# A change to a kernel

A Trainium2 kernel in raw Bass. Each change is traced through the code before it is run; then its result is given, and at the end why.

## The inputs

From the reference program:

~~~python
D_MODEL = 1024
BATCH = 1
SEQ = 512
DEPTH = 1
GRID_W = 64
HEAD_DIM = 64
A_HEADS = D_MODEL // (2 * HEAD_DIM)
A_KV_HEADS = A_HEADS // 4
A_WINDOW = 128
A_BLOCK = 128
B_HEADS = D_MODEL // (2 * HEAD_DIM)
B_KH_MAX = 8
B_KW = 16
D_FF = 4 * D_MODEL
EPS = 1e-6
A_WIDTH = A_HEADS * HEAD_DIM
A_KV_WIDTH = A_KV_HEADS * HEAD_DIM
B_WIDTH = B_HEADS * HEAD_DIM
IN_WIDTH = A_WIDTH + 2 * A_KV_WIDTH + 3 * B_WIDTH + 2 * D_MODEL
DEPTH_2 = 2
N_HEADS = D_MODEL // 128
QK_NOPE_DIM = 64
QK_ROPE_DIM = 32
QK_HEAD_DIM = QK_NOPE_DIM + QK_ROPE_DIM
V_HEAD_DIM = 64
ATTN_WIDTH = N_HEADS * V_HEAD_DIM
Q_LORA_RANK = D_MODEL // 4
KV_LORA_RANK = D_MODEL // 4
ROPE_THETA = 10000.0
Q_BLOCK = 128
FOURIER_WIDTH = D_MODEL // 2
FOURIER_GROUP_DIM = 128
N_FOURIER_GROUPS = FOURIER_WIDTH // FOURIER_GROUP_DIM
N_BRANCHES = 2
NORM_EPS = 1e-6
IN_WIDTH_2 = (Q_LORA_RANK + KV_LORA_RANK + QK_ROPE_DIM + ATTN_WIDTH
            + 2 * FOURIER_WIDTH + N_BRANCHES * D_MODEL)
def setup_inputs(seed=0):
    out = dict(first_inputs(seed))
    for name, value in second_inputs(seed + 1).items():
        if name != "x":
            out[name + "_2"] = value
    return out
def setup_inputs(seed=0):
    import zlib
    import numpy as np
    out = dict(_drawn_inputs(seed))
    spreads = {}
    factors = {'norm_mix': 8.0,
     'b_gate': 8.0,
     'sink': 8.0,
     'rpb': 6.852,
     'norm_mlp': 3.139,
     'norm_final': 2.822,
     'norm_g_2': 4.31,
     'q_latent_g_2': 8.0,
     'kv_latent_g_2': 8.0,
     'w_uq_2': 3.374,
     'q_head_g_2': 8.0,
     'k_head_g_2': 8.0,
     'b_merge_2': 8.0}
    for name, (base, spread) in spreads.items():
        noise = np.random.default_rng([zlib.crc32(name.encode()), seed]).standard_normal(out[name].shape)
        drawn = base * np.exp(spread * noise) if base else spread * noise
        out[name] = __import__('jax').numpy.asarray(drawn.astype(out[name].dtype))
    for name, factor in factors.items():
        out[name] = (out[name] * factor).astype(out[name].dtype)
    return out
~~~

## The kernel

This version passes the check below. Parts that the changes do not touch are left out, as marked.

~~~python
from contextlib import ExitStack
import numpy as np
import concourse.bass as bass
from concourse import mybir
F32 = mybir.dt.float32
F32R = mybir.dt.float32r
ALU = mybir.AluOpType
ACT = mybir.ActivationFunctionType
AX_X = mybir.AxisListType.X
P = 128
SEQ = 512
D = 1024
KT = D // P
TT = SEQ // P
HEADS = 8
HD = 64
HALF = HEADS // 2
# ... lines 18 to 20 left out
QK = 96
NOPE = 64
ROPE = 32
LAT = 256
GRID_W = 64
KH, KW = 8, 16
EPS = 1e-6
MASKED = -1e30
SLAB = 2048
SCOL = 256
GB = 4
# ... lines 32 to 34 left out
TAB_PAD = 64
TAB_H = (2 * KH - 1) * GRID_W
TAB = 8192
BLOCK = KW
HANG = KW // 2
WINDOW = 2 * BLOCK
B_KEYS = (slice(0, 2), slice(1, 3), slice(2, 4), slice(3, None, -3))
B_CHUNKS = ((0, 2), (1, 3), (1, 3), (2, 4))
B_BIAS = (0, 1, 1, 2)
BIAS_ROWS = HEADS * (2 * KH - 1)
# ... lines 45 to 49 left out
QA_PIECES = 2 * HALF
QA_MORE = QA_PIECES - 2
WARM = 11
J_L, JL = 57, 28
J_END = J_L + LAYERS * JL
G_X, G_IN, G_A, G_B, G_MERGE, G_OUT, G_MLP = 0, 8, 26, 34, 42, 74, 82
G_L, GL = 146, 108
# ... lines 57 to 62 left out
LP_MERGE, LP_LAT, LP_HEAD = 0, 2 * KT, 2 * KT + 4
LP_N = LP_HEAD + 2 * QK
PASSES = ((0, 0), (0, 1), (1, 0))
FOURIER = (("dim", 0), ("dim", 1), ("seq", 0), ("dim", 2), ("seq", 1), ("dim", 3), ("seq", 2), ("turn", 0), ("seq", 3))
# ... lines 67 to 73 stand in the diff
        self.k, self.terms = k, tuple(t for t in terms if not isinstance(t[0], int))
        self.k += sum(t[0] * t[1] for t in terms if isinstance(t[0], int))
    def __add__(self, n):
        return Num(self.k + n, *self.terms)
    def __sub__(self, n):
        return self + (-n)
    def __mod__(self, m):
        assert all(per % m == 0 for _, per in self.terms)
        return self.k % m
    def __floordiv__(self, m):
        assert all(per % m == 0 for _, per in self.terms)
        return Num(self.k // m, *((r, per // m) for r, per in self.terms))
    def __mul__(self, m):
        return Num(self.k * m, *((r, per * m) for r, per in self.terms))
    def due(self):
        return self.k > 0
    def value(self):
        v = self.k
        for r, per in self.terms:
            v = r * per + v
        return v
# ... lines 95 to 98 left out
        K = Core()
        K.a, K.out = a, out
# ... lines 101 to 117 left out
def allocate(nc, ctx, K):
    def sb(name, shape, dt):
        return ctx.enter_context(nc.sbuf_tensor(name, shape, dt))
    def semaphore(name):
        return ctx.enter_context(nc.semaphore(name))
    K.lp_all = sb("lp_all", [P, LAYERS, LP_N], F32)
    K.r4 = sb("r4", [P, TT], F32)
    K.v4 = sb("v4", [P, TT], F32)
    K.d4 = sb("d4", [P, TT], F32)
    K.lat_v = sb("lat_v", [P, 2 * TT], F32)
    K.lat_d = sb("lat_d", [P, 2 * TT], F32)
    K.lat_r = sb("lat_r", [P, 2 * TT], F32)
    K.nm = sb("nm", [P, 4], F32)
    raw0 = (nc.sbuf_base + 31) // 32 * 32
    assert raw0 % 2048 == 0
    K.raw = sb("raw", [P, 2, SLAB], F32)
    K.w = sb("w", [P, 2, 2, SLAB], F32R)
    K.x = sb("x", [P, KT, SEQ], F32)
    K.gx = sb("gx", [P, 2, KT, SEQ], F32R)
    K.rstd = sb("rstd", [P, SEQ], F32)
    K.sumsq = sb("sumsq", [P, SEQ], F32)
    K.sq = sb("sq", [P, 2, SEQ], F32)
    K.t = sb("t", [P, 3, SEQ], F32)
# ... lines 141 to 145 left out
    K.ident = sb("ident", [P, P], F32)
    K.ones = sb("ones", [P, P], F32)
    K.rope = sb("rope", [P, TT, ROPE], F32)
    K.head_gain = sb("head_gain", [P, 2, 4], F32)
    K.lp = sb("lp", [P, LP_N], F32)
    K.hs = sb("hs", [P, 2, TT * HEADS], F32)
    K.hd_ = sb("hd_", [P, 2, TT * HEADS], F32)
    K.hr = sb("hr", [P, 2, TT * HEADS], F32)
    K.gains = sb("gains", [P, 4, KT], F32)
    K.norm_all = sb("norm_all", [P, LAYERS + 1, KT], F32)
    K.norm_next = sb("norm_next", [P, KT], F32)
    K.bg = sb("bg", [P, 2 * KT], F32)
    K.sink = sb("sink", [P, HEADS], F32)
    K.den = sb("den", [P, 4], F32)
    K.rden = sb("rden", [P, 4], F32)
    K.prior = sb("prior", [P, TT], F32)
    K.prior2 = sb("prior2", [P, TT], F32)
    K.zeros = sb("zeros", [P, 1], F32)
    K.spare = sb("spare", [P, 1], F32)
    K.unused = sb("unused", [P, 1], F32)
    def at(name, kb, shape, dt, start=None):
# ... lines 167 to 169 left out
    K.pt = {"L": [pt0, at("pt1_l", 0, [P, 2, TT, 2, P], F32R, raw0)]}
    K.pt["A"] = K.pt["B"] = [pt0, at("pt1", 0, [P, 2, TT, 2, P], F32R, raw0 + SLAB * 4)]
    K.hsq = at("hsq", 0, [P, 2, HEADS * QK], F32, p0)
    K.sraw = at("sraw", 0, [P, SCOL + SEQ], F32, p0)
    K.outside = at("outside", 6, [P, TAB // P], F32, p0)
    K.rt = at("rt", 6, [P, 2, 2 * P], F32, p0)
    K.qa = at("qa", 0, [P, 2, HALF, SEQ], F32R)
    K.qsa = at("qsa", 0, [P, 2, HALF, SEQ], F32R)
    K.ka = at("ka", 16, [P, 2, SEQ], F32R)
    K.ka1 = at("ka1", 0, [P, 2, SEQ], F32R, raw0)
    K.va = at("va", 20, [P, 2, TT, P], F32R)
    K.qb = at("qb", 24, [P, 2, HALF, SEQ], F32R)
    K.qsb = at("qsb", 24, [P, 2, HALF, SEQ], F32R)
    K.kvb = at("kvb", 40, [P, 2 * 2 * HALF * SEQ], F32R)
    K.kb1 = K.w[:, 0, :, :].rearrange("p h (t s) -> p h t s", t=HALF)
    n = 2 * HALF * SEQ
    K.kb = K.kvb[:, 0:n].rearrange("p (h t s) -> p h t s", h=2, t=HALF)
    K.vb = K.kvb[:, n:2 * n].rearrange("p (h t s) -> p h t s", h=2, t=TT)
    K.big = K.kvb[:, :].rearrange("p (h t s) -> p h t s", h=2, t=KT)
    K.biasa = at("biasa", 74, [P, 2, 3 * P], F32)
    K.biasb = at("biasb", 77, [P, 2, 3, KH * WINDOW], F32)
    K.sig1 = at("sig1", 74, [P, 4, SEQ], F32)
    K.sumsq_f = at("sumsq_f", 0, [P, SEQ], F32)
    K.sq_f = at("sq_f", 2, [P, 2, SEQ], F32)
    K.xin = at("xin", 24, [P, TT, D], F32)
    K.xout = at("xout", 0, [P, TT, D], F32)
    K.v = at("v", 0, [P, 2, TT, SEQ], F32R)
    K.vp = at("vp", 0, [P, TT, HEADS, 2, HD], F32R)
    K.qk = at("qk", 16, [P, 2, TT, HEADS * QK], F32)
    K.ab = at("ab", 40, [P, 2, 2, TT, SCOL], F32R)
    K.qkh = K.ab[:, :, :, :, :].rearrange("p r h t s -> p (r h t s)").rearrange(
        "p (r q h s) -> p r q h s", r=2, q=2, h=2)
    K.u = at("u", 56, [P, 2, 4, SEQ], F32R)
    K.kpe = at("kpe", 78, [P, SEQ], F32)
    K.z = at("z", 72, [P, 4, SEQ], F32)
    K.sw = at("sw", 80, [P, 2, SCOL], F32R)
    K.alt = at("alt", 82, [P, SEQ], F32R)
    K.sig2 = at("sig2", 16, [P, 4, SEQ], F32)
    K.m2 = at("m2", 24, [P, 2, KT, SEQ], F32R)
    K.halves = at("halves", 0, [P, 2, SEQ], F32, raw0 + SLAB * 4)
    K.z_low = at("z_low", 4, [P, 2, SEQ], F32, raw0 + SLAB * 4)
    K.last_halves = at("last_halves", 24, [P, 2, SEQ], F32)
    K.last_z_low = at("last_z_low", 28, [P, SEQ], F32)
    K.G = [ctx.enter_context(nc.psum_tensor(f"G{i}", [P, 512], F32)) for i in range(GB)]
    K.S = [ctx.enter_context(nc.psum_tensor(f"S{i}", [P, 512], F32)) for i in range(2)]
    K.T = [ctx.enter_context(nc.psum_tensor(f"T{i}", [P, 512], F32)) for i in range(2)]
    K.tabs = [nc.dram_tensor(f"bias_table{i}", (TAB,), F32).ap() for i in range(2)]
    K.rows = nc.dram_tensor("bias_rows", (3 * BLOCK * BIAS_ROWS * WINDOW,), F32).ap()
    K.x_in = [semaphore(f"x_in{i}") for i in range(4)]
    K.qa_in = [semaphore(f"qa_in{i}") for i in range(4)]
    K.qa_used = semaphore("qa_used")
    K.gain_full = semaphore("gain_full")
    K.gain0_ok = semaphore("gain0_ok")
    K.ident_in = semaphore("ident_in")
    K.gain_in = semaphore("gain_in")
    K.par_in = semaphore("par_in")
    K.ones_ok = semaphore("ones_ok")
    K.zero_ok = semaphore("zero_ok")
    K.tab_filled = semaphore("tab_filled")
    K.tab_in = semaphore("tab_in")
    K.w_hi = semaphore("w_hi")
    K.w_lo = semaphore("w_lo")
    K.group_in = semaphore("group_in")
    K.group_hi = semaphore("group_hi")
    K.group_lo = semaphore("group_lo")
    K.fold_ok = semaphore("fold_ok")
    K.va_full = semaphore("va_full")
    K.ka1_in = semaphore("ka1_in")
    K.ka_in = semaphore("ka_in")
    K.kb1_in = semaphore("kb1_in")
    K.kb_in = semaphore("kb_in")
    K.pt_zero = semaphore("pt_zero")
    K.tile_full = semaphore("tile_full")
    K.tile_out = semaphore("tile_out")
    K.split_hi = semaphore("split_hi")
    K.split_lo = semaphore("split_lo")
    K.s_full = semaphore("s_full")
    K.s_taken = semaphore("s_taken")
    K.sq_ok = semaphore("sq_ok")
    K.sum_ok = semaphore("sum_ok")
    K.gx_hi = semaphore("gx_hi")
    K.gx_lo = semaphore("gx_lo")
    K.stat_sqrt = semaphore("stat_sqrt")
    K.prior_ok = semaphore("prior_ok")
    K.prior_diag = semaphore("prior_diag")
    K.prior_full = semaphore("prior_full")
    K.prior_taken = semaphore("prior_taken")
    K.gain_ok = semaphore("gain_ok")
    K.next_ok = semaphore("next_ok")
    K.stat_rec = semaphore("stat_rec")
    K.stat_diag = semaphore("stat_diag")
    K.x_gain = semaphore("x_gain")
    K.x_fin = semaphore("x_fin")
    K.exp_ok = semaphore("exp_ok")
# ... lines 264 to 290 left out
    K.qk_ready = semaphore("qk_ready")
    K.pool_ok = semaphore("pool_ok")
    K.out_done = semaphore("out_done")
# ... lines 294 to 299 stand in the diff
    K.biasb_in = [semaphore(f"biasb_in{i}") for i in range(2)]
    K.rows_in = semaphore("rows_in")
def in_tiles():
# ... lines 303 to 323 left out
def in_halves(K, to, src):
    name, t = to
    q = {"qa": K.qsa, "qb": K.qsb}[name]
    for e in range(2):
        r, other = slice(e * HD, (e + 1) * HD), slice((1 - e) * HD, (2 - e) * HD)
        hi, lo = q[r, e, t, :], q[other, e, t, :]
        if name == "qb":
            hi, lo = blocks(hi)[:, ::-1, :, ::-1], blocks(lo)[:, ::-1, :, ::-1]
# ... lines 332 to 352 left out
class Heads:
# ... lines 354 to 363 left out
    def where(self, n):
        h, i = n // TT % HEADS, n % TT
        lo, hi = {"A": (max(0, i - 1), min(TT, i + 2)), "B": B_CHUNKS[i], "L": (0, TT)}[self.at(n)]
# ... lines 367 to 375 left out
    def split(self, h, q):
        return self.qk0 + 2 * h + q + 1
    def pairs(self, m):
# ... lines 379 to 388 left out
    def first(self, n):
        return 1 if self.at(n) == "A" else 0
# ... lines 391 to 398 left out
def program_sync(nc, sp, K):
    a = K.a
    def slab(j, pieces, pairs=None):
        sp.wait_ge(K.w_lo, (j - 1 + QA_MORE if (j - 3).k >= 0 else Num(HALF)).value())
        if pairs is not None:
            sp.wait_ge(K.pv_done, pairs.value())
        inc = 64 // len(pieces(K.raw[:, j % 2, :]))
        for dst, src, *n in pieces(K.raw[:, j % 2, :]):
            sp.dma_start(dst, src).then_inc(K.w_in_sem[j % 2], n[0] if n else inc)
    def columns(w, c0):
        src = w.rearrange("(k p) n -> p k n", p=P)[:, :, c0] if not isinstance(c0, int) else \
            w.rearrange("(k p) n -> p k n", p=P)[:, :, c0:c0 + SCOL]
        def pieces(raw):
            dst = raw.rearrange("p (k n) -> p k n", k=KT)
            return [(dst[:, 0:4, :], src[:, 0:4, :]), (dst[:, 4:8, :], src[:, 4:8, :])]
        return pieces
    def k_pe(w):
        src = w.rearrange("(k p) n -> p k n", p=P)[:, :, KPE0:KPE0 + P]
        def pieces(raw):
            dst = raw[:, 0:KT * P].rearrange("p (k n) -> p k n", k=KT)
            return [(dst[:, 0:4, :], src[:, 0:4, :]), (dst[:, 4:8, :], src[:, 4:8, :])]
        return pieces
    def qa_rows(i):
        src = a["w_in"][0].rearrange("(k p) n -> p k n", p=P)[:, 2 * i:2 * i + 2, QA0:KVA0]
        dst = K.raw[:, i // 2, :].rearrange("p (k n) -> p k n", k=HALF)[:, i % 2 * 2:i % 2 * 2 + 2, :]
        sp.dma_start(dst, src).then_inc(K.qa_in[i], 16)
    def pair(wa, wb, c0, permuted):
        def cols(w):
            return w[:, c0] if not isinstance(c0, int) else w[:, c0:c0 + SCOL]
        def pieces(raw):
            dst = raw.rearrange("p (k n) -> p k n", k=KT)
            second = (dst[:, HALF:KT, :], cols(wb).rearrange("(k p) n -> p k n", p=P), 32)
# ... lines 431 to 450 left out
    for l in range(LAYERS + 1):
        sp.dma_start(K.norm_all[:, l, :], by_feature(a["norm_g_2"][min(l, LAYERS - 1)]),
                     allow_slow_non_contiguous=True).then_inc(K.par_in, 16)
    for l in range(LAYERS):
# ... lines 455 to 461 left out
        for q, g in enumerate((a["q_head_g_2"], a["k_head_g_2"])):
            sp.dma_start(K.head_gain[0:NOPE, q, l:l + 1], g[l][0:NOPE].rearrange("(k p) -> p k", p=NOPE),
                         allow_slow_non_contiguous=True).then_inc(K.par_in, 16)
# ... lines 465 to 486 left out
    def bias_rows(h):
        for v in range(3):
            src = bass.AP(K.rows.tensor, (v * 2 * BLOCK * BIAS_ROWS + h * (2 * KH - 1)) * BLOCK,
# ... lines 490 to 536 left out
    for i in range(4):
# ... lines 538 to 540 left out
        slab(Num(J_MERGE + 3 * i + 2), pair(a["w_proj_a"][0], a["w_proj_b"][0], i * SCOL, True))
    for i in range(4):
        slab(Num(J_OUT + i), columns(a["w_out"][0], i * SCOL))
    sp.wait_ge(K.split_lo, H_MERGE + KT)
    sp.dma_start(K.sraw[:, 0:SCOL], a["dft_dim"]).then_inc(K.group_in, 16)
    sp.dma_start(K.sraw[:, SCOL:SCOL + SEQ], a["dft_alt"]).then_inc(K.group_in, 16)
    with sp.Fori(0, CHUNKS) as c:
        for i in range(4):
            slab(Num(J_MLP + i, (c, 8)), columns(a["w_up"][0], bass.ds(c * D + i * SCOL, SCOL)))
# ... lines 550 to 555 stand in the diff
        j0 = Num(J_L, (l, JL))
        w_in = of(a["w_in_2"])
        slab(j0, columns(w_in, CQ0))
        slab(j0 + 1, columns(w_in, CKV0))
        slab(j0 + 2, k_pe(w_in))
        slab(j0 + 3, lambda raw: [(raw[:, 0:2 * HEADS * QK].rearrange("p (k n) -> p k n", k=2),
                                   of(a["w_uq_2"]).rearrange("(k p) n -> p k n", p=P))])
        slab(j0 + 4, lambda raw: [(raw.rearrange("p (k n) -> p k n", k=2),
# ... lines 564 to 571 stand in the diff
            r = slice(e * HD, (e + 1) * HD)
            sp.wait_ge(K.tile_out, (A.g_out(h) + 1).value())
            if e == 0 and t == 2:
                sp.wait_ge(K.z_sum, l * HALF + t - 1)
            halves, z_low = out_halves(K, t)
            for to, half in ((K.z[r, t, :], halves[0:HD, e, :]), (z_low[r, :], halves[HD:P, e, :])):
                sp.dma_start(to, half).then_inc(K.z_in[e], 16)
# ... lines 579 to 596 left out
def program_pool(nc, pool, K):
# ... lines 598 to 605 left out
    def probabilities(A):
        for n in range(A.total):
            _, _, _, lo, hi = A.where(n)
# ... lines 609 to 631 left out
    def scaled_x(k):
        pool.wait_ge(K.prior_taken, 1)
        pool.wait_ge(K.x_gain, k + 1)
        nc.gpsimd.tensor_tensor(K.x[:, k, :], K.x[:, k, :], K.sumsq[:, :], ALU.mult).then_inc(K.x_fin, 1)
# ... lines 636 to 648 left out
    def rotate(l, q, i):
        half = ROPE // 2
# ... lines 651 to 662 left out
        nc.gpsimd.tensor_tensor(x1, x1, cos, ALU.mult).then_inc(K.rope_ok, 1)
        nc.gpsimd.tensor_tensor(x2, x2, cos, ALU.mult).then_inc(K.rope_ok, 1)
        pool.wait_ge(K.rope_ok, (r + 4).value())
        nc.gpsimd.tensor_tensor(x1, x1, rb, ALU.subtract).then_inc(K.rope_ok, 1)
        nc.gpsimd.tensor_tensor(x2, x2, ra, ALU.add).then_inc(K.rope_ok, 1)
    def key_scaled(l, h):
# ... lines 669 to 672 left out
        r = K.hr[:, 1, :].rearrange("p (t h) -> p t h", t=TT)[:, :, h:h + 1]
        nc.gpsimd.tensor_tensor(v, v, r.broadcast_to([P, TT, QK]), ALU.mult).then_inc(K.key_ok, 1)
    def z_summed(l, t):
# ... lines 676 to 688 stand in the diff
    sums(Num(0))
    pool.wait_ge(K.tab_filled, 32)
    nc.gpsimd.memset(K.pt["A"][0][:, :, 2, 0, :].bitcast(F32), 0.0).then_inc(K.pt_zero, 1)
# ... lines 692 to 695 left out
    for k in range(1, KT):
        for i, (total, square) in enumerate(((K.sumsq_f, K.sq_f), (K.sumsq, K.sq))):
# ... lines 698 to 701 left out
            nc.gpsimd.tensor_tensor(total[:, :], total[:, :], square[:, k % 2, :], ALU.add).then_inc(K.sum_ok, 1)
    for l in range(LAYERS):
        for i, (one, two) in enumerate(((K.sq[:, 0, :], K.sq[:, 1, :]), (K.hsq[:, 0, 0:SEQ], K.hsq[:, 1, 0:SEQ]))):
            pool.wait_ge(K.lat_sq, Num(2 * i + 2, (l, 4)).value())
            nc.gpsimd.tensor_tensor(one, one, two, ALU.add).then_inc(K.lat_sum, 1)
        for q in range(2):
            gain(l, q)
            rotate(l, q, 0)
            rotate(l, q, 1)
        for t in range(4):
# ... lines 712 to 721 stand in the diff
                z_summed(l, HALF - 1)
            pool.wait_ge(K.sig_ok, (sig_num(l, 4 + t) + 1).value())
            nc.gpsimd.tensor_tensor(K.sq[:, t % 2, :], K.sq[:, t % 2, :], K.t[:, t % 3, :],
                                    ALU.mult).then_inc(K.pool_ok, 1)
            pool.wait_ge(K.pool_ok, Num(4 + 2 * t + 1, (l, 12)).value())
            if t in (0, HALF - 1):
                pool.wait_ge(K.z_sum, l * HALF + (HALF - 1 if t == 0 else HALF))
            nc.gpsimd.tensor_tensor(K.t[:, t % 3, :], K.sq[:, t % 2, :], K.z[:, t, :],
# ... lines 730 to 735 stand in the diff
def sig_num(l, k):
    return Num(16 + k, (l, 24))
def program_act(nc, act, K):
# ... lines 739 to 749 stand in the diff
        j = k // HALF
        act.wait_ge(K.qa_in[k // 2], 16)
        nc.scalar.activation(qa_order(K.w[:, j, 0, :], k % HALF), qa_raw_order(K.raw[:, j, :], k % HALF),
                             ACT.Copy).then_inc(K.w_hi, 1)
    def norm_tile(norm, k, gains, ready):
        act.wait_ge(K.tile_out, ready.value())
        if k > 2:
            act.wait_ge(K.sum_ok, (norm * (KT - 1) + k - 2).value())
        nc.scalar.activation(K.sq[:, k % 2, :] if k else K.sumsq[:, :], K.x[:, k, :],
                             ACT.Square).then_inc(K.sq_ok, 1)
        nc.scalar.activation(K.gx[:, 0, k, :], K.x[:, k, :], ACT.Copy,
                             scale=gains[:, k:k + 1]).then_inc(K.gx_hi, 1)
    def final_tile(k, ready):
# ... lines 763 to 768 left out
        nc.scalar.activation(K.sq[:, k % 2, :] if k else K.sumsq[:, :], K.x[:, k, :], ACT.Square,
                             scale=gain).then_inc(K.sq_ok, 1)
        nc.scalar.activation(K.gx[:, 0, k, :], K.x[:, k, :], ACT.Copy,
                             scale=K.gains[:, 3, k:k + 1]).then_inc(K.gx_hi, 1)
# ... lines 773 to 775 left out
    def hi(dst, src):
        nc.scalar.activation(dst, src, ACT.Copy).then_inc(K.split_hi, 1)
    def qk_hi(A, h):
        for q in range(2):
# ... lines 780 to 786 stand in the diff
            width = A.first(n) + (hi_ - lo) * P
            act.wait_ge(K.s_taken, (S + n + 1).value())
            if (U + n - 2).due():
                act.wait_ge(K.trans_full, (U + n - 2).value())
            nc.scalar.activation(K.t[:, n % 3, 0:width], K.sq[:, n % 2, 0:width], ACT.Exp, bias=K.nm[:, n % 4:n % 4 + 1],
                                 scale=-1.0, accum_out=K.den[:, n % 4:n % 4 + 1]).then_inc(K.exp_ok, 1)
        def out_hi(h):
            act.wait_ge(K.pv_done, A.pairs(2 * h + 1).value())
# ... lines 795 to 797 left out
            nc.scalar.activation(A.rows(h, q[r, 0, t, :]), A.in_order(h, K.G[A.g_out(h) % GB][r, :]),
                                 ACT.Copy).then_inc(K.y_hi, 1)
        def half_out(h):
            act.wait_ge(K.pv_done, A.pairs(2 * h + 1).value())
            moved = 2 * 16 * (A.layer * HALF + h // 2)
            if moved:
                act.wait_ge(K.z_in[h % 2], moved)
            nc.scalar.activation(out_halves(K, h // 2)[0][:, h % 2, :], K.G[A.g_out(h) % GB][:, :], ACT.Copy).then_inc(K.tile_out, 1)
        exps(0)
# ... lines 807 to 812 stand in the diff
            if n == 1 and meanwhile is not None:
                meanwhile()
            if A.turned(n) is not None:
                qk_hi(A, A.turned(n))
            if A.last_of(n) is not None:
                (half_out if A.kind == "L" else out_hi)(A.last_of(n))
            if n + 2 < A.total and (n or meanwhile is None):
                exps(n + 2)
            m, e = n // 2, n % 2
            _, _, _, lo, hi_ = A.where(n)
# ... lines 823 to 856 left out
    for k in range(KT):
        act.wait_ge(K.tile_full, F_X + k + 1)
        nc.scalar.activation(K.gx[:, 0, k, :], x_bank(K, k)[:, :], ACT.Copy,
                             scale=K.gains[:, 0, k:k + 1]).then_inc(K.gx_hi, 1)
# ... lines 861 to 877 left out
    last = -1
    for k, (j, _, form, to) in enumerate(IN_TILES[:-1]):
        if j != last:
# ... lines 881 to 883 left out
            last = j
# ... lines 885 to 898 left out
    def chunk(c, last=False):
        for i in range(8):
            split(Num(J_MLP + i + 1, (c, 8)), Num(F_MLP + 2 * i, (c, 16)))
            for k in range(2 * i, 2 * i + 2):
                if i < 4:
                    h = Num(H_MLP + k, (c, 8))
                    act.wait_ge(K.tile_out, Num(G_MLP + k + 1, (c, 16)).value())
                    act.wait_ge(K.split_lo, (h - 1).value())
                    nc.scalar.activation(K.sq[:, k % 2, :], K.t[:, k % 3, :], ACT.Square).then_inc(K.up_sq, 1)
                    nc.scalar.activation(K.big[:, 0, k, :], K.t[:, k % 3, :], ACT.Square).then_inc(K.split_hi, 1)
                elif last:
                    final_tile(k - KT, Num(G_MLP + k + 1, (c, 16)))
    with act.Fori(0, CHUNKS - 1) as c:
# ... lines 912 to 918 stand in the diff
    for l in range(LAYERS):
        j, g, f, h, s = (Num(n, (l, per)) for n, per in ((J_L, JL), (G_L, GL), (F_L, FL), (H_L, HL), (S_L, SL)))
        act.wait_ge(K.lp_ok, Num(1, (l, 1)).value())
        split(j + 1, f)
# ... lines 923 to 928 left out
        for k in range(4):
# ... lines 930 to 933 left out
            nc.scalar.activation(K.u[:, 0, k, :], K.t[:, k % 3, :], ACT.Copy,
                                 scale=K.lp[:, LP_LAT + k:LP_LAT + k + 1]).then_inc(K.split_hi, 1)
# ... lines 936 to 940 left out
        for t in range(TT):
            for half in range(2):
                k = 2 * t + half
                act.wait_ge(K.tile_out, (g + 12 + k + 1).value())
                hi(K.vp[:, t, half * HALF:(half + 1) * HALF, 0, :],
                   K.t[:, k % 3, 0:SCOL].rearrange("p (h c) -> p h c", c=HD))
        for i in range(4):
            if i < 2:
# ... lines 949 to 955 stand in the diff
                    if Num(n - 1, (l, 2 * TT)).due():
                        act.wait_ge(K.head_red, Num(n - 1, (l, 2 * TT)).value())
# ... lines 958 to 961 left out
                if i < 2:
                    for m in {0: (), TT - 1: (TT - 2, TT - 1)}.get(k, (k - 1,)):
                        if k == TT - 1 and m == TT - 2:
                            split(j + 8, f + 24)
                        act.wait_ge(K.fold_ok, Num(m + 1, (l, TT)).value())
                        hi(K.u[:, 0, m, :], K.sq[:, m % 2, :])
                else:
# ... lines 969 to 974 stand in the diff
                load_table(ACT.Exp)
            if (stage, grp) == ("seq", 0):
                split(j + 10, f + 28)
            if stage == "dim":
                for half in range(2):
                    act.wait_ge(K.tile_full, (f + gi + 1).value())
                    c = ab_columns(half)
                    nc.scalar.activation(K.ab[:, grp % 2, 0, 2 * half:2 * half + 2, c],
# ... lines 983 to 999 stand in the diff
        for i in range(2):
            split(j + 11 + i, f + 56 + 2 * i)
            for t in range(2 * i, 2 * i + 2):
                act.wait_ge(K.pool_ok, Num(4 + 2 * t - 2, (l, 12)).value())
                act.wait_ge(K.tile_out, (g + 64 + t + 1).value())
                sigmoid(K.sq[:, t % 2, :], K.t[:, t % 3, :])
                if t:
                    branch_hi(t - 1)
# ... lines 1008 to 1013 stand in the diff
            if i == 0:
                act.wait_ge(K.next_ok, Num(1, (l, 1)).value())
# ... lines 1016 to 1025 stand in the diff
        dve.wait_ge(K.w_hi, k + 1)
        nc.vector.tensor_tensor(qa_order(K.w[:, j, 1, :], i), qa_raw_order(K.raw[:, j, :], i),
                                qa_order(K.w[:, j, 0, :], i).bitcast(F32), ALU.subtract).then_inc(K.w_lo, 1)
    def lo(dst, src, hi, h):
        dve.wait_ge(K.split_hi, (h + 1).value())
        nc.vector.tensor_tensor(dst, src, hi.bitcast(F32), ALU.subtract).then_inc(K.split_lo, 1)
    def lo_gain(dst, src, gain, hi, done):
        nc.vector.scalar_tensor_tensor(out=dst, in0=src, scalar=gain, in1=hi.bitcast(F32), op0=ALU.mult,
                                       op1=ALU.subtract).then_inc(done, 1)
# ... lines 1035 to 1037 left out
    def full(f):
        dve.wait_ge(K.tile_full, (f + 1).value())
    def psum(g):
        return K.G[g % GB]
# ... lines 1042 to 1105 left out
    def attention(A, first=None, second=None, third=None):
        U, S = A.u0, A.s0
# ... lines 1108 to 1228 left out
    last = -1
    for k, (j, _, form, to) in enumerate(IN_TILES[:-1]):
        if j != last:
            split(Num(j + 1))
            last = j
# ... lines 1234 to 1260 left out
    def chunk(c, last=False):
        def up_lo(k):
            lo(K.big[:, 1, k, :], K.sq[:, k % 2, :], K.big[:, 0, k, :], Num(H_MLP + k, (c, 8)))
        for i in range(8):
            for k in range(2 * i, 2 * i + 2):
                g, f = Num(G_MLP + k, (c, 16)), Num(F_MLP + k, (c, 16))
                if i < 4:
                    full(f)
                    nc.vector.scalar_tensor_tensor(out=K.t[:, k % 3, :], in0=psum(g)[:, :], scalar=0.0, in1=K.rstd[:, :],
                                                   op0=ALU.max, op1=ALU.mult).then_inc(K.tile_out, 1)
                else:
                    residual(k - KT, g, f)
                    if last and k > KT:
                        gx_lo(k - KT - 1, K.gains[:, 3, :], Num(2 * KT))
# ... lines 1275 to 1277 left out
                    up_lo(k)
            if not last or i < 7:
                split(Num(J_MLP + i + 2, (c, 8)))
# ... lines 1281 to 1286 stand in the diff
    chunk(CHUNKS - 1, True)
    gx_lo(KT - 1, K.gains[:, 3, :], Num(2 * KT))
    stat(Num(2), Num(S_NF))
    nc.vector.tensor_copy(K.prior[:, :], K.r4[:, :]).then_inc(K.prior_ok, 1)
    for l in range(LAYERS):
        j, g, f, h, s = (Num(n, (l, per)) for n, per in ((J_L, JL), (G_L, GL), (F_L, FL), (H_L, HL), (S_L, SL)))
# ... lines 1293 to 1333 left out
        def v_lo(i):
            t, heads = i // 2, slice(i % 2 * HALF, (i % 2 + 1) * HALF)
            lo(K.vp[:, t, heads, 1, :], K.t[:, i % 3, 0:SCOL].rearrange("p (h c) -> p h c", c=HD), K.vp[:, t, heads, 0, :],
               h + 4 + i)
        for t in range(TT):
            for half in range(2):
# ... lines 1340 to 1342 left out
                src = psum(g + k)[:, :].rearrange("p (h c) -> p h c", h=n)
                dst = K.qk[:, 1, t, :].rearrange("p (h c) -> p h c", h=HEADS)[:, half * n:(half + 1) * n, 0:NOPE]
# ... lines 1345 to 1354 left out
        def fold(k):
            dve.wait_ge(K.tile_out, (g + 20 + k + 1).value())
            u, half = K.t[:, k % 3, :], SEQ // 2
            folded = K.sq[:, k % 2, :]
            if k >= 2:
                dve.wait_ge(K.split_lo, (h + 12 + k - 1).value())
            nc.vector.tensor_copy(folded[:, 0::half], u[:, 0::half])
            nc.vector.tensor_tensor(folded[:, 1:half], u[:, 1:half], u[:, :half:-1], ALU.add)
            nc.vector.tensor_tensor(folded[:, half + 1:SEQ], u[:, 1:half], u[:, :half:-1],
                                    ALU.subtract).then_inc(K.fold_ok, 1)
        def u_lo(k):
            lo(K.u[:, 1, k, :], K.sq[:, k % 2, :], K.u[:, 0, k, :], h + 12 + k)
        def head_roots():
            dve.wait_ge(K.head_sqrt, Num(1, (l, 1)).value())
# ... lines 1369 to 1376 stand in the diff
                    nc.vector.tensor_reduce(K.hs[:, n // TT, (n % TT) * HEADS:(n % TT + 1) * HEADS],
                                            K.hsq[:, n % 2, :].rearrange("p (h c) -> p h c", h=HEADS), AX_X,
                                            ALU.add).then_inc(K.head_red, 1)
                if k == HEAD_ROOT - 1:
                    dve.wait_ge(K.head_red, Num(2 * TT, (l, 2 * TT)).value())
                    nc.vector.tensor_scalar(K.hs[:, :, :], K.hs[:, :, :], 1.0 / QK, EPS, ALU.mult, ALU.add).then_inc(K.head_v, 1)
                if i < 2:
                    if k < 3:
                        dve.wait_ge(K.split_lo, (h + 12).value())
# ... lines 1386 to 1392 left out
                    if k == TT - 1:
                        split(j + 8)
                        fold(k)
                        u_lo(k - 1)
                        u_lo(k)
                else:
                    normed(K.z[:, k - 4, :], g + 20 + k, f + 20 + k)
# ... lines 1400 to 1406 stand in the diff
                for half in range(2):
                    ab += 1
                    c = ab_columns(half)
                    part = K.ab[:, grp % 2, :, 2 * half:2 * half + 2, c]
                    dve.wait_ge(K.ab_hi, Num(ab, (l, 8)).value())
# ... lines 1412 to 1431 stand in the diff
        for i in range(2):
            split(j + 11 + i)
            for t in range(2 * i, 2 * i + 2):
                if t == 3:
                    za_lo(0)
                    dve.wait_ge(K.split_lo, (h + 21).value())
# ... lines 1438 to 1458 left out
def program_pe(nc, pe, K):
    def product(bank, pairs, stop_sem):
        for i, (lhs, rhs) in enumerate(pairs):
            mm = nc.tensor.matmul(bank, lhs, rhs, start=(i == 0), stop=(i == len(pairs) - 1))
        if stop_sem is not None:
            mm.then_inc(stop_sem, 1)
# ... lines 1465 to 1468 left out
    def fm(g, w, x, kts=KT, ready=None):
        b = bank(g)
        for k in range(kts):
            if ready is not None:
                ready(k)
            for i, (p, q) in enumerate(PASSES):
                mm = nc.tensor.matmul(b[:, :], w(p, k), x(q, k), start=(k == i == 0),
# ... lines 1476 to 1512 left out
    def attention(A, meanwhile=None):
        U, S = A.u0, A.s0
# ... lines 1515 to 1680 left out
    for l in range(LAYERS):
# ... lines 1682 to 1703 left out
        for i, sums in enumerate((K.sq[:, 0, :], K.hsq[:, 0, 0:SEQ])):
            for t in range(TT):
                mm = nc.tensor.matmul(K.S[(s + 3) % 2][:, i * TT + t:i * TT + t + 1], sums[:, t * P:(t + 1) * P],
# ... lines 1707 to 1709 left out
        for i, n in enumerate((HEADS * QK // 2, SEQ)):
            slab_ready(j + 3 + i)
            w = K.w[:, (j + 3 + i) % 2, :, 0:4 * n].rearrange("p h (k c) -> p h k c", k=2)
            for t in range(TT):
                for half in range(2):
                    b = bank(g + 4 + 8 * i + 2 * t + half)
                    pairs = [(K.u[:, p, 2 * i + k, t * P:(t + 1) * P], w[:, q, k, half * n:(half + 1) * n])
# ... lines 1717 to 1720 left out
            if i == 0:
                for t in range(TT):
                    mm = nc.tensor.transpose(K.T[0][:, t * ROPE:(t + 1) * ROPE], K.kpe[0:ROPE, t * P:(t + 1) * P],
# ... lines 1724 to 1728 left out
        gi, heads = 28, Heads(K, "L", l)
        for stage, grp in FOURIER:
            if stage == "dim":
                pe.wait_ge(K.split_lo, (h + 12 + grp + 1).value())
                for half in range(2):
                    b = bank(g + gi)
                    for i, t in enumerate((2 * half, 2 * half + 1)):
                        pairs = [(K.u[:, p, grp, t * P:(t + 1) * P], K.sw[:, q, 0:SCOL]) for p, q in PASSES]
                        product(b[:, i * SCOL:(i + 1) * SCOL], pairs, K.tile_full if i else None)
                    gi += 1
            elif stage == "turn":
                turn(heads, grp)
                gi += 2
            else:
                b = bank(g + gi)
# ... lines 1744 to 1753 stand in the diff
            slab_ready(j + 10 + k // 2)
            fm(g + 64 + k, wcol(j + 10 + k // 2, k % 2), gx)
        def branches_ready():
            pe.wait_ge(K.split_lo, (h + 24).value())
# ... lines 1758 to 1761 left out
    g = Num(G_L + LAYERS * GL)
    for k in range(2 * TT):
        b = bank(g + k)
        pe.wait_ge(K.tile_out, (g if k % 2 else g - KT // 2).value())
        for i in range(KT // 2):
            kt = (k % 2) * (KT // 2) + i
            mm = nc.tensor.transpose(b[:, i * P:(i + 1) * P], K.x[:, kt, (k // 2) * P:(k // 2 + 1) * P], K.ident[:, :])
# ... lines 1769 to 1783 stand in the diff
        "k_head_g_2", "w_attn_proj_2", "w_fourier_proj_2", "b_merge_2", "w_out_2"]
def constants():
    f = np.float32
# ... lines 1787 to 1800 left out
    half = ROPE // 2
# ... lines 1802 to 1818 left out
~~~

## The check

Each version is built for the chip and then run in the instruction-level simulator with its race detector on. The run must end, and the outputs must be finite and agree with the reference within bounds. A version can fail by a data race, a semaphore race, a deadlock, NaN or inf, wrong values, a read of memory that it has not written, or a refusal by the build. The simulator fills memory that was never written with NaN and refuses most reads of bytes that still belong to an earlier tile.

## Change 1, to the kernel above

~~~diff
--- before.py
+++ after.py
@@ -67,7 +67,7 @@
 HEAD_SQUARES = ((0, 1), (2, 3), (4, 5), (6, 7), (), (), (), ())
 HEAD_ROOT = 4
 SUM_AT = (14, 22, 30)
-GAIN_AT = {2: (0, 1, 2, 3), 3: (4, 5, 6, 7)}
+X_AT = ((0, 1, 2), (3, 4, 5), (6, 7), ())
 PAR_DMAS = 6 + LAYERS * 9
 class Num:
     def __init__(self, k, *terms):
@@ -294,6 +294,9 @@
     K.y_hi = semaphore("y_hi")
     K.z_in = [semaphore(f"z_in{i}") for i in range(2)]
     K.z_sum = semaphore("z_sum")
+    K.fq_ok = semaphore("fq_ok")
+    K.fz_ok = semaphore("fz_ok")
+    K.low_ok = semaphore("low_ok")
     K.ab_hi = semaphore("ab_hi")
     K.w_in_sem = [semaphore(f"slab_in{i}") for i in range(2)]
     K.biasa_in = [semaphore(f"biasa_in{i}") for i in range(2)]
@@ -550,6 +553,11 @@
         for i in range(4):
             down = a["w_down"][0][bass.ds(c * D, D), :]
             slab(Num(J_MLP + 4 + i, (c, 8)), columns(down, i * SCOL))
+    def dft_pieces(raw):
+        dst, src = raw.rearrange("p (k n) -> p k n", k=TT), a["dft_seq"].rearrange("(k p) n -> p k n", p=P)
+        half = SEQ // 2
+        return [(dst[:, 0:2, 0:half + 1], src[:, 0:2, 0:half + 1], 32), (dst[:, 2:TT, 0:half], src[:, 2:TT, 0:half], 16),
+                (dst[:, 0:2, half + 1:half + 2], src[:, 2:TT, 0:1], 16)]
     for l in range(LAYERS):
         def of(w):
             return w[bass.ds(l, 1)].rearrange("o r c -> (o r) c")
@@ -564,8 +572,7 @@
                                    of(a["w_ukv_2"]).rearrange("(k p) n -> p k n", p=P))])
         for k, c0 in enumerate((UF0, UF0 + SCOL, ZF0, ZF0 + SCOL)):
             slab(j0 + 5 + k, columns(w_in, c0))
-        slab(j0 + 9, lambda raw: [(raw.rearrange("p (k n) -> p k n", k=TT),
-                                   a["dft_seq"].rearrange("(k p) n -> p k n", p=P))])
+        slab(j0 + 9, dft_pieces)
         slab(j0 + 10, columns(w_in, ZA0))
         def z_halves(h):
             t, e, A = h // 2, h % 2, Heads(K, "L", l)
@@ -676,13 +683,20 @@
         for e in range(2):
             pool.wait_ge(K.z_in[e], 2 * 16 * (l * HALF + t + 1))
         nc.gpsimd.tensor_tensor(K.z[:, t, :], K.z[:, t, :], out_halves(K, t)[1], ALU.add).then_inc(K.z_sum, 1)
-    def slab_low(l):
+    def fourier_gated(l, grp):
+        pool.wait_ge(K.tile_out, Num(G_L + fourier_tile(grp, "seq"), (l, GL)).value())
+        nc.gpsimd.tensor_tensor(K.z[:, grp, :], K.t[:, (grp + 2) % 3, :], K.z[:, grp, :], ALU.mult).then_inc(K.fz_ok, 1)
+    def slab_low(l, i):
         j = Num(J_L + 10, (l, JL))
-        s = j % 2
-        pool.wait_ge(K.w_hi, (j + 1 + QA_MORE).value())
-        pool.wait_ge(K.w_lo, (j + QA_MORE).value())
-        nc.gpsimd.tensor_tensor(K.w[:, s, 1, :], K.raw[:, s, :], K.w[:, s, 0, :].bitcast(F32),
-                                ALU.subtract).then_inc(K.w_lo, 1)
+        s, n = j % 2, SLAB // TT
+        c = slice(i * n, (i + 1) * n)
+        if i == 0:
+            pool.wait_ge(K.w_hi, (j + 1 + QA_MORE).value())
+        if i == TT - 1:
+            pool.wait_ge(K.w_lo, (j + QA_MORE).value())
+            pool.wait_ge(K.low_ok, (TT - 1) * (l + 1))
+        nc.gpsimd.tensor_tensor(K.w[:, s, 1, c], K.raw[:, s, c], K.w[:, s, 0, c].bitcast(F32),
+                                ALU.subtract).then_inc(K.w_lo if i == TT - 1 else K.low_ok, 1)
     def silu_f(l, t):
         pool.wait_ge(K.sig_ok, (sig_num(l, t) + 1).value())
         nc.gpsimd.tensor_tensor(K.z[:, t, :], K.z[:, t, :], sig_f(K, t), ALU.mult).then_inc(K.pool_ok, 1)
@@ -712,10 +726,9 @@
             silu_f(l, t)
             if t % 2:
                 key_scaled(l, t // 2)
-        slab_low(l)
-        if l == 0:
-            for k in range(KT):
-                scaled_x(k)
+        for grp in range(TT):
+            fourier_gated(l, grp)
+            slab_low(l, grp)
         probabilities(Heads(K, "L", l))
         for t in range(HALF):
             if t == 2:
@@ -730,6 +743,8 @@
                                     ALU.mult).then_inc(K.pool_ok, 1)
         for i in range(4):
             mixed(K.sig2, Num(H_L + 24 + 2 * i, (l, HL)), Num(G_L + 68 + 8 * i, (l, GL)))
+            for k in X_AT[i] if l == 0 else ():
+                scaled_x(k)
         sums(Num(4, (l, 1)))
 def sig_f(K, t):
     return K.sq[:, t, :] if t < 2 else K.t[:, t - 1, :]
@@ -739,11 +754,11 @@
     a = K.a
     act.dma_start(K.ident[:, :], a["ident"]).then_inc(K.ident_in, 16)
     act.dma_start(K.t[0:KT, 0, 0:P], a["norm_mix"][0].rearrange("(k p) -> k p", p=P)).then_inc(K.gain_in, 16)
-    def split(j, used, n=SLAB):
+    def split(j, used, n=SLAB, cut=whole):
         act.wait_ge(K.w_in_sem[j % 2], ((j // 2) * 64).value())
         if used.due():
             act.wait_ge(K.tile_full, used.value())
-        nc.scalar.activation(K.w[:, j % 2, 0, 0:n], K.raw[:, j % 2, 0:n], ACT.Copy).then_inc(K.w_hi, 1)
+        nc.scalar.activation(cut(K.w[:, j % 2, 0, 0:n]), cut(K.raw[:, j % 2, 0:n]), ACT.Copy).then_inc(K.w_hi, 1)
     def load_table(function):
         nc.scalar.activation(K.unused[:, :], K.ident[:, 0:1], function)
     def split_qa(k):
@@ -780,7 +795,7 @@
             act.wait_ge(K.tile_full, A.f_qk(h, q).value())
             nc.scalar.activation(K.qkh[0:QK, h % 2, q, 0, :], K.G[(A.g_qk(h) + q) % GB][0:QK, :], ACT.Copy,
                                  scale=1.0 if q else K.head_gain[0:QK, 0, A.layer:A.layer + 1]).then_inc(K.qk_hi, 1)
-    def attention(A, meanwhile=None):
+    def attention(A, meanwhile=None, first=None):
         U, S = A.u0, A.s0
         def exps(n):
             _, _, _, lo, hi_ = A.where(n)
@@ -807,6 +822,8 @@
         if A.kind == "L":
             qk_hi(A, 1)
         exps(1)
+        if first is not None:
+            first()
         if meanwhile is not None:
             exps(2)
         for n in range(A.total):
@@ -912,7 +929,7 @@
         chunk(c)
     act.wait_ge(K.group_in, 32)
     nc.scalar.activation(K.sw[:, 0, :], K.sraw[:, 0:SCOL], ACT.Copy).then_inc(K.group_hi, 1)
-    nc.scalar.activation(K.alt[:, :], K.sraw[:, SCOL:SCOL + SEQ], ACT.Copy).then_inc(K.group_hi, 1)
+    nc.scalar.activation(K.alt[:, 0:SEQ // 2 + 1], K.sraw[:, SCOL:SCOL + SEQ // 2 + 1], ACT.Copy).then_inc(K.group_hi, 1)
     act.wait_ge(K.gain_ok, 1)
     chunk(CHUNKS - 1, True)
     stat(Num(2), Num(S_NF))
@@ -949,7 +966,7 @@
                 split(j + 6 + i, f + 20 + 2 * i)
             for k in range(2 * i, 2 * i + 2):
                 if k == 5:
-                    split(j + 9, f + 26)
+                    split(j + 9, f + 26, cut=dft_part)
                 for n in HEAD_SQUARES[k]:
                     q, t = divmod(n, TT)
                     act.wait_ge(K.tile_out, (g + (4, 12)[q] + 2 * t + 2).value())
@@ -969,6 +986,9 @@
                     act.wait_ge(K.tile_out, (g + 20 + k + 1).value())
                     act.wait_ge(K.split_lo, (h + 12 + TT).value())
                     sigmoid(sig_f(K, k - 4), K.z[:, k - 4, :])
+        def fourier_hi(grp):
+            act.wait_ge(K.fz_ok, Num(grp + 1, (l, TT)).value())
+            hi(K.u[:, 0, grp, :], K.z[:, grp, :])
         gi, heads = 28, Heads(K, "L", l)
         for stage, grp in FOURIER:
             if (stage, grp) == ("seq", 2):
@@ -983,17 +1003,20 @@
                                          K.G[(g + gi) % GB][:, :].rearrange("p (t c) -> p t c", t=2)[:, :, c],
                                          ACT.Copy).then_inc(K.ab_hi, 1)
                     gi += 1
-                for k in GAIN_AT.get(grp, ()) if l == 0 else ():
-                    nc.scalar.activation(K.x[:, k, :], K.x[:, k, :], ACT.Copy,
-                                         scale=K.gains[:, 2, k:k + 1]).then_inc(K.x_gain, 1)
+                if grp >= 2:
+                    fourier_hi(grp - 2)
             elif stage == "turn":
                 qk_hi(heads, grp)
+                fourier_hi(2)
                 gi += 2
             else:
-                act.wait_ge(K.tile_out, (g + gi + 1).value())
-                hi(K.u[:, 0, grp, :], K.t[:, (grp + 2) % 3, :])
+                if grp == 0:
+                    act.wait_ge(K.pool_ok, Num(4, (l, 12)).value())
+                act.wait_ge(K.tile_full, (f + gi + 1).value())
+                nc.scalar.activation(K.sq[:, grp % 2, 0:SEQ // 2], K.G[(g + gi) % GB][:, SEQ // 2:SEQ],
+                                     ACT.Copy).then_inc(K.fq_ok, 1)
                 gi += 1
-        attention(heads)
+        attention(heads, first=lambda: fourier_hi(3))
         def branch_hi(t):
             act.wait_ge(K.pool_ok, Num(4 + 2 * t + 2, (l, 12)).value())
             hi(K.v[:, 0, t, :], K.t[:, t % 3, :])
@@ -1008,6 +1031,9 @@
         for i in range(4):
             merge(K.sig2, K.m2, K.lp[:, LP_MERGE:LP_MERGE + 2 * KT], j + 12 + 3 * i, g + 68 + 8 * i,
                   f + 60 + 8 * i, Num(KT + 2 * i, (l, KT)), i, (lambda: branch_hi(HALF - 1)) if i == 0 else None)
+            for k in X_AT[i] if l == 0 else ():
+                nc.scalar.activation(K.x[:, k, :], K.x[:, k, :], ACT.Copy,
+                                     scale=K.gains[:, 2, k:k + 1]).then_inc(K.x_gain, 1)
         load_table(ACT.Sqrt)
         for i in range(4):
             split(j + 24 + i + 1, f + 92 + 2 * i)
@@ -1016,10 +1042,10 @@
             for k in range(2 * i, 2 * i + 2):
                 norm_tile(Num(4, (l, 1)), k, K.norm_next, g + 100 + k + 1)
 def program_vector(nc, dve, K):
-    def split(j, n=SLAB):
+    def split(j, n=SLAB, cut=whole):
         dve.wait_ge(K.w_hi, (j + 1 + QA_MORE).value())
         s = j % 2
-        nc.vector.tensor_tensor(K.w[:, s, 1, 0:n], K.raw[:, s, 0:n], K.w[:, s, 0, 0:n].bitcast(F32),
+        nc.vector.tensor_tensor(cut(K.w[:, s, 1, 0:n]), cut(K.raw[:, s, 0:n]), cut(K.w[:, s, 0, 0:n]).bitcast(F32),
                                 ALU.subtract).then_inc(K.w_lo, 1)
     def split_qa(k):
         j, i = divmod(k, HALF)
@@ -1281,6 +1307,7 @@
     with dve.Fori(0, CHUNKS - 1) as c:
         chunk(c)
     dve.wait_ge(K.group_hi, 2)
+    nc.vector.memset(K.alt[:, SEQ // 2 + 1:SEQ].bitcast(F32), 0.0)
     nc.vector.tensor_tensor(K.sw[:, 1, :], K.sraw[:, 0:SCOL], K.sw[:, 0, :].bitcast(F32),
                             ALU.subtract).then_inc(K.group_lo, 1)
     dve.wait_ge(K.gain_ok, 1)
@@ -1369,8 +1396,10 @@
             rsqrt(K.hr[:, :, :], K.hd_[:, :, :], K.hs[:, :, :], K.head_rec, Num(0, (l, 4)))
             nc.vector.tensor_scalar(K.hr[:, 0, :], K.hr[:, 0, :], -float(QK) ** -0.5, None, ALU.mult).then_inc(K.head_scaled, 1)
         for i in range(4):
-            if i != 2:
+            if i < 2:
                 split(j + 6 + i)
+            if i == 3:
+                split(j + 9, cut=dft_part)
             for k in range(2 * i, 2 * i + 2):
                 for n in HEAD_SQUARES[k]:
                     dve.wait_ge(K.head_sq, Num(n + 1, (l, 2 * TT)).value())
@@ -1400,7 +1429,13 @@
                 if k == HEAD_ROOT:
                     head_roots()
         def branch_lo(grp):
-            lo(K.u[:, 1, grp, :], K.t[:, (grp + 2) % 3, :], K.u[:, 0, grp, :], h + 16 + grp)
+            lo(K.u[:, 1, grp, :], K.z[:, grp, :], K.u[:, 0, grp, :], h + 16 + grp)
+        def unfold(grp, of):
+            y, q, half = K.t[:, (grp + 2) % 3, :], K.sq[:, grp % 2, :], SEQ // 2
+            dve.wait_ge(K.fq_ok, Num(grp + 1, (l, TT)).value())
+            nc.vector.tensor_tensor(y[:, 1:half], of[:, 1:half], q[:, 1:half], ALU.add)
+            nc.vector.tensor_tensor(y[:, :half:-1], of[:, 1:half], q[:, 1:half], ALU.subtract)
+            nc.vector.tensor_copy(y[:, 0::half], of[:, 0:half + 1:half]).then_inc(K.tile_out, 1)
         gi, ab, heads = 28, 0, Heads(K, "L", l)
         for stage, grp in FOURIER:
             if stage == "dim":
@@ -1412,20 +1447,20 @@
                     nc.vector.tensor_tensor(part[:, 1], psum(g + gi)[:, :].rearrange("p (t c) -> p t c", t=2)[:, :, c],
                                             part[:, 0].bitcast(F32), ALU.subtract).then_inc(K.tile_out, 1)
                     gi += 1
+                if grp >= 2:
+                    branch_lo(grp - 2)
             elif stage == "turn":
                 qk_lo(heads, grp)
+                branch_lo(2)
                 gi += 2
             else:
                 dve.wait_ge(K.pool_ok, Num(4, (l, 12)).value())
                 if grp == 3:
-                    dve.wait_ge(K.split_lo, (h + 17).value())
-                full(f + gi)
-                nc.vector.tensor_tensor(K.t[:, (grp + 2) % 3, :], psum(g + gi)[:, :], K.z[:, grp, :],
-                                        ALU.mult).then_inc(K.tile_out, 1)
-                if grp < 3:
-                    branch_lo(grp)
+                    dve.wait_ge(K.fz_ok, Num(1, (l, TT)).value())
+                unfold(grp, psum(g + gi)[:, :])
                 gi += 1
-        attention(heads, lambda: branch_lo(3))
+        dve.wait_ge(K.tile_out, (g + gi).value())
+        attention(heads, second=lambda: branch_lo(3))
         def za_lo(t):
             lo(K.v[:, 1, t, :], K.t[:, t % 3, :], K.v[:, 0, t, :], h + 20 + t)
         dve.wait_ge(K.w_lo, (j + 11 + QA_MORE).value())
@@ -1744,10 +1779,16 @@
                 pe.wait_ge(K.tile_out, (g + fourier_tile(grp)).value())
                 slab_ready(j + 9)
                 w = K.w[:, (j + 9) % 2, :, :].rearrange("p h (k c) -> p h k c", k=TT)
-                pairs = [(K.ab[:, grp % 2, p, t, t // 2 * P:(t // 2 + 1) * P], w[:, q, t, :])
-                         for t in range(TT) for p, q in PASSES]
-                pairs += [(K.ab[:, grp % 2, p, TT // 2, 0:P], K.alt[:, :]) for p in range(2)]
-                product(b[:, :], pairs, K.tile_full)
+                half, last = SEQ // 2, K.ab[:, grp % 2, :, TT // 2, 0:P]
+                nc.tensor.matmul(b[:, :], last[:, 0], K.alt[:, :], start=True, stop=False)
+                nc.tensor.matmul(b[:, 0:half + 2], last[:, 1], K.alt[:, 0:half + 2], start=False, stop=False)
+                for t in range(TT):
+                    even = t < TT // 2
+                    c, dst = (slice(0, half + 2), b[:, 0:half + 2]) if even else (slice(0, half), b[:, half:SEQ])
+                    for i, (p, q) in enumerate(PASSES):
+                        mm = nc.tensor.matmul(dst, K.ab[:, grp % 2, p, t, t // 2 * P:(t // 2 + 1) * P], w[:, q, t, c],
+                                              start=False, stop=(t == TT - 1 and i == len(PASSES) - 1))
+                mm.then_inc(K.tile_full, 1)
                 gi += 1
         attention(heads)
         for k in range(4):
@@ -1769,15 +1810,19 @@
         mm.then_inc(K.tile_full, 1)
 def ab_columns(half):
     return slice(0, SCOL) if half else slice(0, P)
+def whole(ap):
+    return ap
+def dft_part(ap):
+    return ap.rearrange("p (k n) -> p k n", k=TT)[:, :, 0:SEQ // 2 + 2]
 def out_halves(K, t):
     if t == HALF - 1:
         return K.last_halves, K.last_z_low[:, :]
     return K.halves, K.z_low[:, t % 2, :]
-def fourier_tile(grp):
+def fourier_tile(grp, at="dim"):
     n = 28
     for stage, of in FOURIER:
         n += 1 if stage == "seq" else 2
-        if (stage, of) == ("dim", grp):
+        if (stage, of) == (at, grp):
             return n
 _INS = ["x", "norm_mix", "w_in", "b_gate", "sink", "rpb", "w_proj_a", "w_proj_b", "w_out", "norm_mlp", "w_up", "w_down",
         "norm_final", "norm_g_2", "w_in_2", "q_latent_g_2", "kv_latent_g_2", "w_uq_2", "w_ukv_2", "q_head_g_2",
~~~

### Trace

1. Hunks in order.
   - `GAIN_AT` becomes `X_AT` (x tiles per merge step).
   - Semaphores `fq_ok`, `fz_ok`, `low_ok` are added.
   - SP loads `dft_seq` in three pieces into raw slot (j0+9)%2.
   - Pool gains `fourier_gated` (reads `K.t`, writes `K.z`), a four-part `slab_low`, and a later `scaled_x`.
   - ACT gains the `cut` argument, a `first` callback, a shorter `alt` copy, `fourier_hi` from `K.z`, an `fq` copy of half a G bank into `K.sq`, and x gains after `merge`.
   - DVE gains the `alt` memset, a cut split, `unfold`, `branch_lo` from `z`, a `tile_out` wait, and `second=` for the callback.
   - PE splits the sequence product into columns 0:258 and 256:512. The helpers `whole`, `dft_part` and `fourier_tile(at)` follow.

2. DMA count. The pieces increment by 32, 16 and 16, so 64 in all. `n[0] if n else inc` takes these values, so `inc = 64 // 3` is unused. `split` waits on multiples of 64, which matches. The third piece moves `src[:, 2:TT, 0:1]` to `dst[:, 0:2, half+1:half+2]`. Both shapes are [128,2,1], with 256 four-byte runs, far below the descriptor limit. The slow-flag calls shown have a rearranged last dimension; here it is sliced from a unit-step one. Whether the builder objects to such short runs cannot be read off, so a small risk remains.

3. Are unwritten bytes read by `dft_part`? It covers columns 0:258 of every k. For k=0,1, columns 0:257 and 257 are loaded. For k=2,3, columns 256 and 257 keep data of slab j0+7, a full `columns` load in the same slot. They are written and finite, and PE takes `slice(0, half)` for those k. No unwritten read.

4. Arithmetic. The `ab` columns fed to rows above 256 are the second 128. This reads as cosine rows first and sine rows after, though the constants are left out. Let P(s) be the even part and Q(s) the sine part. The bank gets P(s) at 0..256 and Q(s) at 256+s. Column 256 overlaps with Q(0), and column 257 receives the weight copied from sine column 0. Under sine weights both extra terms are zero, since sin(0)=0. So column 256 is P(256) and column 257+ is Q(1..255).

5. `unfold`: `y[1:256] = of + q`. `y[:, :half:-1]` runs 511..257, which is 255 elements, matching `of[:, 1:half]`, so y[512-s]=P(s)-Q(s). `of[:, 0:half+1:half]` gives columns 0 and 256, two elements, for `y[:, 0::half]`. The shapes and the symmetry hold.

6. PSUM bits. The first matmul has `start=True` over all 512 columns, and `alt` is zero from 257 on through the memset. All later ones use `start=False` over subranges with set bits, so they add. The Trainium skill gives the flagless matmul exactly that rule, in its page on the Partial Sum Buffer. Widths 512, 258 and 256 stay within one bank. `K.alt[:, 0:half+2]` reads column 257, which the memset wrote. The memset precedes the DVE instruction incrementing `group_lo` on one FIFO queue. The PE wait on it is in left-out lines. ACT writes only 0:257, so the two writes are disjoint.

7. Bank conflict between ACT and DVE? ACT reads the bank after `tile_full (f+gi+1)`. DVE waits `fq_ok >= grp+1` before it reads. PE refills after `tile_out`, incremented by the last DVE read. The three are serial.

8. `K.sq` reuse. Tiles are seq0=32, seq1=35, seq2=38, seq3=41. `fq` of group 0 needs silu done: ACT waits `pool_ok` 4, closing it for both halves. `fq` of group 2 rewrites sq[0], read by unfold 0. PE waits `tile_out >= g+35` before seq2, beyond 33, and ACT waits the resulting `tile_full`. Group 3 rewrites sq[1]: PE waits g+38, beyond seq1's 36. Both are ordered.

9. `K.t` reuse. y slots are 2,0,1,2. Unfold 3 rewrites t[2], read by Pool for group 0, after `fz_ok >= 1`. Next, `exps(0)` writes t[0] and `exps(1)` t[1]: ACT has passed `fourier_hi(2)`, hence `fz_ok >= 3`. `exps(2)` writes t[2]: `first()` waits `fz_ok >= 4`, and with `meanwhile` None `exps(2)` comes inside the loop. Closed.

10. `fourier_gated` waits are g+33, 36, 39, 42 for grp 0..3, each right after its unfold increments. The DVE wait of g+gi = g+42 is met by its own earlier increments. ACT's next `tile_out` increment, in `half_out`, follows `pv_done` and so cannot stand in for one of these.

11. Is there a cycle? ACT at dim2 waits `fz_ok` 1. Pool needs unfold 0, which needs `fq_ok` 1, issued at seq0 before. At dim3, Pool must have passed `slab_low(0)`, needing `w_hi` of j+10. ACT did that split at ("seq",0). At turn, `fz_ok` 3 needs unfold 2 at tile 38, earlier on DVE. `fourier_hi(3)` needs tile 41, after `qk_lo`, and ACT issued `fq` 3 before `attention`. `exps(1)` precedes it and needs two `s_taken`. DVE would block in `branch_lo(3)` if its callback came before the second take. The move to `second=` suits this, but the place of that call is left out.

12. `slab_low`: parts 0,1,2 give `low_ok` 3 per layer, and the last waits `(TT-1)*(l+1)` = 3, 6, as well as `w_lo` for slab j+9. It then gives one `w_lo`. Parts together cover 4×512 = 2048 elements. j=67 is slot 1, shared with `halves`. `half_out` follows `pv_done`, which needs `probabilities`, later on Pool. The low part overwrites w of slab j+8: the `w_hi` wait follows ACT's `f+28` wait. Closed.

13. `z` and `u`. `fourier_hi(0)` writes u[0,0] after ACT has seen dim0's `tile_full`, so its matmuls have read it. `branch_lo` waits `split_hi`, reached after `fz_ok`. The order 0,1,2,3 is the same on ACT and DVE, so h+16+grp agrees. DMA into z[0] waits the head's `half_out`, beyond branch work on group 0. z[3] is refilled only for heads 6 and 7.

14. Later x scaling. `X_AT` covers 0..7 in order, so `x_gain >= k+1` counts correctly. Pool waits for ACT's merge i after its own `mixed` i. Only a `merge(i)` needing `mixed(i+1)` would form a cycle, and nothing printed says so. Does `sumsq` survive? Its next printed writer is `norm_tile` k=0 after tile g+100, a product over all of m2, which needs `mixed` 3, issued after `scaled_x(7)` on Pool. The residual's wait on `x_fin` lies in left-out lines, and the total remains 8.

15. Weighing. The riskiest access is the reuse of `K.t` across Pool, DVE and ACT, closed by `act.wait_ge(K.fz_ok, ...)` inside `first()`. Remaining doubt lies in the tiny DMA piece and the hidden callback position. No printed line yields a fault, so the forecast is a pass.

Verdict before the run: it passes the check (chance of passing: 80 in 100).

### Result

The version was refused by the build.

~~~text
ValueError: Your last dimension for raw ap.ap=[[4096, 128], [512, 2]] isn't contiguous! This results in O(n) DMAs for 1 element each. Fix or silence with `dma_start(..., allow_slow_non_contiguous=True)` or `with nc.allow_non_contiguous_dma(reason=...)`, which add [1, 1] padding
  line 103, in build: @block.sync
  line 105, in _: program_sync(nc, sp, K)
  line 575, in program_sync: slab(j0 + 9, dft_pieces)
  line 410, in slab: sp.dma_start(dst, src).then_inc(K.w_in_sem[j % 2], n[0] if n else inc)
~~~

## Trying a fix

The build rejects a view inside `slab(j0 + 9, dft_pieces)`. Its steps fit the destination: 4096 is one partition of `raw` (2 times `SLAB`), with 128 partitions, and `[512, 2]` is the two k blocks. In the new piece `dst[:, 0:2, half + 1:half + 2]` the columns 257:258 have length one, so no unit-step dimension remains and the step of 512 comes last. Step 2 of the trace noticed the short runs but took the unit-step slice to be enough. `src[:, 2:TT, 0:1]` has the same one-column form. A repair can keep column 257 filled from source column 0 while giving both views a contiguous last dimension. Widening both to two columns does so. Destination column 258 of blocks 0 and 1 is spare, since `dft_part` ends at 258, exclusive.

~~~diff
--- before.py
+++ after.py
@@ -558,5 +558,5 @@
         half = SEQ // 2
         return [(dst[:, 0:2, 0:half + 1], src[:, 0:2, 0:half + 1], 32), (dst[:, 2:TT, 0:half], src[:, 2:TT, 0:half], 16),
-                (dst[:, 0:2, half + 1:half + 2], src[:, 2:TT, 0:1], 16)]
+                (dst[:, 0:2, half + 1:half + 3], src[:, 2:TT, 0:2], 16)]
     for l in range(LAYERS):
         def of(w):
~~~

Both views now end in a unit-step run of two elements, so the refusal should go. Destination columns 257:259 stay inside the 512 of each block and clear of the first piece, 0:257. The increments remain 32, 16 and 16, which is 64, and nothing reads column 258. The remaining risk is a second fault that the build stopped short of: the split accumulation in PSUM, the reuse of `K.t`, or the callback order. Chance of passing: 82 in 100.

The patched version passed the check.

The pass confirms that two-column views are accepted and that the change's order and values hold in the simulator; the patched version was not run on a chip. The patch cures the refusal by giving both views a unit-step last dimension. It undoes no part of the change and moves one unused column more per block. The short runs remain: the piece still has 256 of them, now of eight bytes instead of four, so what is gone is the form that the builder refuses, not the small size of the runs. No other printed piece of `dft_pieces` needs mending.

## Why change 1 failed

The rule for this kernel in raw Bass comes from the builder's message: a last dimension that is not contiguous is refused unless the call permits it. The DMA page of the Trainium skill gives the cost behind it, one descriptor per element. Here the dimension of size one does not count as that last dimension. Before the change the load of `dft_seq` was one piece with full rows, so each block had a unit-step run of 512 elements. The first two pieces of the new load still have runs of 257 and 256.

On a chip. The build refuses this version, so no program exists and nothing reaches a chip.

The trace in hindsight. Step 2 went wrong. It reached the right piece and computed "256 four-byte runs", then left only "a small risk", on this ground: "The slow-flag calls shown have a rearranged last dimension; here it is sliced from a unit-step one." That assumed that a size-1 last dimension counts as contiguous. The test that matters is the step of the last dimension once the size-1 one is dropped, here 512 for the destination, which step 2 did not look at. Its comparison with the descriptor limit answered another question.

The printed code argued for caution. The kernel marks loads such as `K.norm_all[:, l, :]` and `K.head_gain[0:NOPE, q, l:l + 1]` with `allow_slow_non_contiguous=True`, while `slab` passes no such flag. The destination of the second is itself one column sliced from a unit-step dimension, so the flagged calls were not as different as step 2 held.

Step 15 named "the tiny DMA piece" as a remaining doubt, yet wrote "No printed line yields a fault" and left 80 for a pass. The pass of the patched version bears out its forecast for the rest of the change.

To carry over. When a change adds a DMA that takes a single column out of several rows or blocks, drop the size-1 dimensions and look at the step of what is then last. If that is a dimension beside the partitions and its step is larger than 1, as with `[512, 2]` here, the builder refuses the call in raw Bass unless it carries `allow_slow_non_contiguous=True` or the matching context. Where a neighbouring column is spare on both sides, a run of two elements avoids the case.
